# A change to a kernel

A Trainium2 kernel in Tile for eight cores. Each change is traced through the code before it is run; then its result is given, and at the end why.

## The inputs

From the reference program:

~~~python
D_MODEL = 1024
BATCH = 1
SEQ = 1024
DEPTH = 1
CHUNK = 64
N_META = 16
BLOCK = math.gcd(N_META, CHUNK)
N_MIXERS = 2
N_LAYERS_A = (DEPTH + N_MIXERS - 1) // N_MIXERS
N_LAYERS_B = DEPTH // N_MIXERS
EPS = 1e-6
D_FF = 2816
A_HEADS = 8
A_DK = D_MODEL // 2 // A_HEADS
A_DV = D_MODEL // A_HEADS
A_CONV = 4
A_QK = A_HEADS * A_DK
A_V = A_HEADS * A_DV
A_COLS = 2 * A_QK + 2 * A_V + 2 * A_HEADS
B_HEADS = 8
B_DK = 128
B_DV = D_MODEL // B_HEADS
B_F = B_HEADS * B_DK
B_I = B_HEADS * B_DV
B_COLS = 2 * B_F + 2 * B_I
kernel_name = 'hybrid_mlstm_hgrn2_macaron_trunk'
_drawn_inputs = setup_float32
def setup_float32(seed: int = 0) -> dict:
    key = jax.random.key(0)
    ks = jax.random.split(key, 16)
    f32 = jnp.float32
    x = jax.random.normal(ks[0], (BATCH, SEQ, D_MODEL), f32)
    meta_tokens = jax.random.normal(ks[1], (N_META, D_MODEL), f32)
    norm_gains = 1.0 + 0.1 * jax.random.normal(ks[2], (DEPTH, 6, D_MODEL), f32)
    ffn_w_in = jax.random.normal(ks[3], (DEPTH, 2, D_MODEL, 2 * D_FF), f32) * D_MODEL ** -0.5
    ffn_w_out = jax.random.normal(ks[4], (DEPTH, 2, D_FF, D_MODEL), f32) * D_FF ** -0.5
    a_w_in = jax.random.normal(ks[5], (N_LAYERS_A, D_MODEL, A_COLS), f32) * D_MODEL ** -0.5
    a_conv_w = jax.random.normal(ks[6], (N_LAYERS_A, A_CONV, 2 * A_QK), f32) * A_CONV ** -0.5
    a_conv_b = 0.01 * jax.random.normal(ks[7], (N_LAYERS_A, 2 * A_QK), f32)
    i_bias = 0.1 * jax.random.normal(ks[8], (N_LAYERS_A, A_HEADS), f32)
    f_bias_a = jnp.linspace(3.0, 6.0, A_HEADS, dtype=f32)[None, :] + 0.1 * jax.random.normal(ks[9], (N_LAYERS_A, A_HEADS), f32)
    a_gate_b = jnp.concatenate([i_bias, f_bias_a], axis=-1)
    a_w_out = jax.random.normal(ks[10], (N_LAYERS_A, A_V, D_MODEL), f32) * A_V ** -0.5
    b_w_in = jax.random.normal(ks[11], (N_LAYERS_B, D_MODEL, B_COLS), f32) * D_MODEL ** -0.5
    b_f_bias = 0.1 * jax.random.normal(ks[12], (N_LAYERS_B, B_F), f32)
    b_lb_raw = 0.5 * jax.random.normal(ks[13], (DEPTH, B_F), f32)
    b_g_norm = 1.0 + 0.1 * jax.random.normal(ks[14], (N_LAYERS_B, B_I), f32)
    b_w_out = jax.random.normal(ks[15], (N_LAYERS_B, B_I, D_MODEL), f32) * B_I ** -0.5
    return {'x': x, 'meta_tokens': meta_tokens, 'norm_gains': norm_gains, 'ffn_w_in': ffn_w_in,
            'ffn_w_out': ffn_w_out, 'a_w_in': a_w_in, 'a_conv_w': a_conv_w, 'a_conv_b': a_conv_b,
            'a_gate_b': a_gate_b, 'a_w_out': a_w_out, 'b_w_in': b_w_in, 'b_f_bias': b_f_bias,
            'b_lb_raw': b_lb_raw, 'b_g_norm': b_g_norm, 'b_w_out': b_w_out}
def setup_float32(seed=0):
    import zlib
    import numpy as np
    out = dict(_drawn_inputs(seed))
    spreads = {}
    factors = {'a_conv_b': 3.946}
    for name, (base, spread) in spreads.items():
        noise = np.random.default_rng([zlib.crc32(name.encode()), seed]).standard_normal(out[name].shape)
        drawn = base * np.exp(spread * noise) if base else spread * noise
        out[name] = __import__('jax').numpy.asarray(drawn.astype(out[name].dtype))
    for name, factor in factors.items():
        out[name] = (out[name] * factor).astype(out[name].dtype)
    return out
def setup_inputs():
    return {k: jnp.asarray(v).astype(jnp.bfloat16) for k, v in setup_float32(0).items()}
~~~

## The kernel

This version passes the check below. Parts that the changes do not touch are left out, as marked.

~~~python
import contextlib
# ... lines 2 to 7 stand in the diff
ALU = mybir.AluOpType
ET = mybir.EngineType
GROUPS = [list(range(8))]
D = 1024
# ... lines 12 to 17 stand in the diff
    v = ap.unsqueeze(axis)
    shape = list(v.shape)
    shape[axis] = n
    return v.to_broadcast(shape)
def kernel(tc, ins, outs):
    nc = tc.nc
    out = outs[0][0]
    x = ins["x"][0]
    meta = ins["meta_tokens"]
    MT = [128, 128, 96]
    stack = contextlib.ExitStack()
    with stack:
        wp = stack.enter_context(tc.sbuf_pool(name="wp", bufs=1))
        cp = stack.enter_context(tc.sbuf_pool(name="cp", bufs=1))
        actp = stack.enter_context(tc.sbuf_pool(name="actp", bufs=1))
        work = stack.enter_context(tc.sbuf_pool(name="work", bufs=2))
        pp = stack.enter_context(tc.psum_pool(name="pp", bufs=8))
        def bank(name):
            return pp.tile([128, 512], F32, name=name, tag="bank")
        pid = nc.sync.partition_id()
        manual = contextlib.ExitStack()
        manual.enter_context(tc.manual_schedule(engines={ET.PE, ET.Activation, ET.DVE, ET.Pool}))
        ident = cp.tile([128, 128], BF, name="ident")
        identf = cp.tile([128, 128], F32, name="identf")
        ones_d = cp.tile([128, 128], BF, name="ones_d")
        ones_2d = cp.tile([128, 128], BF, name="ones_2d")
        onesf = cp.tile([128, 128], F32, name="onesf")
        eps = cp.tile([128, 1], F32, name="eps")
        mhalf = cp.tile([128, 1], F32, name="mhalf")
        logk = cp.tile([128, 1], F32, name="logk")
        nc.scalar.preload_act_table_set("silu_and_others")
        nc.vector.memset(ones_d[:], 1.0 / D)
        nc.vector.memset(identf[:], 1.0)
        nc.gpsimd.affine_select(identf[:], identf[:], [[-1, 128]], ALU.is_equal, 0.0, base=0, channel_multiplier=1)
        nc.vector.memset(eps[:], EPS)
        nc.vector.memset(mhalf[:], -0.5)
        nc.vector.tensor_copy(ident[:], identf[:])
        nc.vector.memset(ones_2d[:], 2.0 / D)
        nc.vector.memset(onesf[:], 1.0)
        nc.vector.memset(logk[:], math.log(KSCALE))
        recv = [actp.tile([128, 8, 130], BF, name=f"recv{m}") for m in range(3)]
        zr = actp.tile([8, 2, 130], F32, name="zr")
# ... lines 60 to 68 stand in the diff
        def warm(n):
            w = bank("warm")
            for _ in range(n):
                nc.tensor.matmul(w[:, 0:128], lhsT=ones_d[:], rhs=ones_d[:], start=True, stop=True, skip_group_check=True)
        warm(20)
        sstack = stack.enter_context(contextlib.ExitStack())
        sp_ = sstack.enter_context(tc.sbuf_pool(name="startup", bufs=1))
        win0 = sp_.tile([128, 8, 2, 352], BF, name="win0")
        def xtile(name, n=128):
            return sp_.tile([128, 1024], BF, name=name, tag="xt", bufs=8)
# ... lines 79 to 92 left out
        for k in range(4):
            for h in range(2):
                nc.sync.dma_start(out=win0[:, 2 * k:2 * k + 2, h],
                                  in_=wsrc[:, 2 * k:2 * k + 2, h, bass.ds(pid * 352, 352)])
# ... lines 97 to 101 left out
        nc.sync.dma_start(out=xo[:], in_=x[bass.ds(pid * 128, 128), :])
        nc.sync.dma_start(out=xom[0:2], in_=meta[bass.ds(pid * 2, 2), :])
        cw = cp.tile([5, 128], BF, name="cw")
        for half in range(2):
            sl = bass.ds(pid * 64 + 512 * half, 64)
            nc.sync.dma_start(out=cw[0:4, 64 * half:64 * half + 64], in_=ins["a_conv_w"][0, :, sl])
            nc.sync.dma_start(out=cw[4:5, 64 * half:64 * half + 64], in_=ins["a_conv_b"][0:1, sl])
        gb = cp.tile([8, 2], BF, name="gb")
        for g in range(2):
            nc.sync.dma_start(out=gb[:, g:g + 1], in_=ins["a_gate_b"][0, bass.ds(pid + 8 * g, 1)].partition_broadcast(8))
# ... lines 112 to 118 stand in the diff
            last.append(i)
            if len(last) > 3:
                tc.add_manual_dep(
                    i.ins, last[-4].ins.name,
                    mybir.DependencyInfo(mybir.DependencyClass.Sync, mybir.DependencyReason.DATA), reason="depth")
        def unit(name):
            return wp.tile([128, 2048], BF, name=name, tag="W", bufs=NW)
# ... lines 126 to 134 left out
        for c in range(12):
            w = unit(f"ain{c}")[:].rearrange("p (k f) -> p k f", k=8)
            ain.append(w)
            for hf in range(2):
                wload(w[:, 4 * hf:4 * hf + 4], aw[:, 4 * hf:4 * hf + 4, 256 * c:256 * c + 256])
# ... lines 140 to 143 left out
        for q in range(4):
            w = unit(f"aout{q}")[:].rearrange("p (k d) -> p k d", k=2)
            aout.append(w)
# ... lines 147 to 167 left out
        gT = cp.tile([128, 6, 8], F32, name="gT")
# ... lines 169 to 184 left out
        def scale(t, src, n):
# ... lines 186 to 209 left out
        def piece_mm(m, b, pg, pu, k):
            s0, s1 = BL[b]
            n = (s1 - s0) * 130
            M = MT[m]
# ... lines 214 to 218 left out
        def piece_ev(m, b, pg, pu):
            s0, s1 = BL[b]
            n = (s1 - s0) * 130
            M = MT[m]
# ... lines 223 to 298 left out
        def prep_res(res, gain, n, name, eng):
            rg = work.tile([128, 8, 130], BF, name="rg", tag="rg", bufs=1)
            rsq = work.tile([128, 8, 130], BF, name="rsq", tag="rsq", bufs=1)
            eng.tensor_tensor(rsq[:, :, 0:n], res, res, ALU.mult)
            eng.tensor_tensor(rg[:, :, 0:n], res, bc(gain, 2, n), ALU.mult)
            return rg, rsq
        def res_sum(rsq, n):
            sp = bank("sa")
            for d in range(8):
                nc.tensor.matmul(sp[:, 0:n], lhsT=ones_d[:], rhs=rsq[:, d, 0:n], start=(d == 0), stop=(d == 7))
            A = work.tile([128, 130], F32, name="A", tag="A", bufs=1)
            nc.vector.tensor_copy(A[:, 0:n], sp[:, 0:n])
            return A
        def post_norm(mm, ybanks, gy, gu, res, rg, A, n, name):
            ysq = work.tile([128, 8, 130], BF, name="ysq", bufs=1)
            yg = work.tile([128, 8, 130], BF, name="yg", bufs=1)
            yx = work.tile([128, 8, 130], BF, name="yx", bufs=1)
            ygq = work.tile([128, 8, 130], BF, name="ygq", bufs=1)
            ygg = work.tile([128, 8, 130], BF, name="ygg", bufs=1)
            sp = bank("sums")
            sq = bank("sumq")
            def sums(j):
                for d in (2 * j, 2 * j + 1):
                    nc.tensor.matmul(sq[:, 0:n], lhsT=ones_d[:], rhs=ysq[:, d, 0:n],
                                     start=(d == 0), stop=(d == 7), skip_group_check=True)
                for i, (st, src) in enumerate(((ones_2d, yx), (ones_d, ygq))):
                    for d in (2 * j, 2 * j + 1):
                        nc.tensor.matmul(sp[:, n * i:n * i + n], lhsT=st[:], rhs=src[:, d, 0:n],
                                         start=(d == 0 and i == 0), stop=(d == 7), skip_group_check=True)
            t = work.tile([128, 8, 130], BF, name="tt", bufs=1)
            for j, yb in enumerate(ybanks):
                mm(j)
                if j:
# ... lines 332 to 339 stand in the diff
            sums(3)
            warm(42)
            ln = work.tile([128, 130], F32, name="ln")
            r = work.tile([128, 130], BF, name="r")
            nc.scalar.activation(ln[:, 0:n], sq[:, 0:n], AF.Ln, bias=eps[:])
            nc.scalar.activation(r[:, 0:n], ln[:, 0:n], AF.Exp, scale=-0.5)
            s2 = work.tile([128, 130], F32, name="s2")
            nc.vector.tensor_tensor(s2[:, 0:n], r[:, 0:n], sp[:, n:2 * n], ALU.mult)
            nc.vector.tensor_tensor(s2[:, 0:n], s2[:, 0:n], sp[:, 0:n], ALU.add)
            nc.vector.tensor_tensor(s2[:, 0:n], s2[:, 0:n], r[:, 0:n], ALU.mult)
            nc.vector.tensor_tensor(s2[:, 0:n], s2[:, 0:n], A[:, 0:n], ALU.add)
            nc.vector.tensor_scalar(s2[:, 0:n], s2[:, 0:n], 0.0, None, ALU.max)
            ln2 = work.tile([128, 130], F32, name="ln2")
# ... lines 353 to 359 stand in the diff
            for d in range(0, 8, 2):
                nc.vector.tensor_tensor(u[:, d:d + 2], t[:, d:d + 2, 0:n], bc(r2[:, 0:n], 1, 2), ALU.mult)
            h = cp.tile([128, 8, n], BF, name="h" + name)
            def h_fn():
                nc.vector.tensor_tensor(h[:], yg[:, :, 0:n], bc(r[:, 0:n], 1, 8), ALU.mult)
# ... lines 365 to 370 stand in the diff
                yb[d // 2][:, 130 * (d % 2):130 * (d % 2) + 130],
                lhsT=wout1[m][r // 2][:MT[m], r % 2, 128 * d:128 * d + 128], rhs=recv[m][:MT[m], r],
                start=(m == 0 and r == 0 and d % 2 == 0), stop=(m == 2 and r == 7), skip_group_check=True)
        for m in range(2):
            for r in range(8):
                for d in range(8):
                    out1_mm(m, r, d)
            if m == 0:
                rg, rsq = prep_res(xoT[:], gT[:, 2], 130, "1", nc.vector)
                A1 = res_sum(rsq, 130)
        wg = cp.tile([128, 8, 16], BF, name="wg")
        nc.vector.tensor_copy(wg[:].rearrange("p k (h g) -> p k h g", g=2), wgr[:].rearrange("p k (g h) -> p k h g", g=2))
        def out1_last(j):
            for r in range(8):
# ... lines 385 to 411 stand in the diff
                                 rhs=u2[:, k, 0:n], start=(k == 0 and j % 2 == 0), stop=(k == 7), skip_group_check=True)
        gi = mx.tile([8, 130], F32, name="gi")
# ... lines 414 to 457 stand in the diff
            po = 64 * (b // 2)
# ... lines 459 to 552 stand in the diff
        def conv(dst_ps, n, t0):
            for j in range(4):
                nc.tensor.matmul(dst_ps, lhsT=cdiag[:, j], rhs=z[:, t0 + j:t0 + j + n], start=(j == 0), stop=(j == 3))
        sgo = actp.tile([128, 8, 128], BF, name="sgo", tag="sgo")
        def og_part(b):
            ps = bank("og")
            for jj in range(2):
                proj(ps[:, 128 * jj:128 * jj + 128], 8, 2 * b + jj, 128)
            return lambda: nc.scalar.activation(sgo[:, 2 * b:2 * b + 2].rearrange("p a t -> p (a t)"), ps[:, 0:256], AF.Tanh, scale=0.5)
        cps = [bank("cps0"), bank("cps1")]
        cpm = bank("cpm")
        conv(cps[0][:], 512, 16)
        conv(cpm[:, 0:16], 16, 0)
# ... lines 566 to 633 stand in the diff
            c0, c1 = grp[g]
            op = bank("op")
            ops.append(op)
            for c in range(c0, c1):
                o = op[:, 129 * (c - c0):129 * (c - c0) + 129]
                nc.tensor.matmul(o, lhsT=PT[:, c], rhs=v1[:, c], start=(c == c0), stop=False, skip_group_check=True)
                nc.tensor.matmul(o, lhsT=qg[:, c], rhs=Sb[:, c], start=False, stop=True, skip_group_check=True)
        def out_ev(g):
# ... lines 642 to 645 left out
            nc.vector.scalar_tensor_tensor(dv, ov[:, :, 128], -1.0, emm[:, c0:c1], ALU.mult, ALU.max)
            nc.vector.tensor_tensor(dv, dv, ov[:, :, 128], ALU.max)
            nc.vector.reciprocal(dv, dv)
            nc.vector.tensor_tensor(ytok[:, c0:c1], ov[:, :, 0:128], bc(dv, 2, 128), ALU.mult)
        def out_tp(g):
            c0, c1 = grp[g]
            for c in range(c0, c1):
                nc.tensor.transpose(ytpb[:, c], ytok[:, c], ident[:])
            nc.scalar.activation(yT[:, c0:c1], ytpb[:, c0:c1], AF.Copy)
        out_mm(0)
        out_ev(0)
        out_mm(1)
        out_ev(1)
        out_tp(0)
# ... lines 660 to 673 stand in the diff
            nc.vector.tensor_tensor(yo[:, k], yr[:, k], sgo[:, k], ALU.mult)
        ob = [bank(f"ob{j}") for j in range(4)]
        def out_proj(j):
            for k in range(8):
                for d in (2 * j, 2 * j + 1):
                    nc.tensor.matmul(ob[j][:, 128 * (d % 2):128 * (d % 2) + 128], lhsT=aout[k // 2][:, k % 2, 128 * d:128 * d + 128],
                                     rhs=yo[:, k], start=(k == 0 and d % 2 == 0), stop=(k == 7), skip_group_check=True)
        h2_fn, u3 = post_norm(out_proj, ob, gT[:, 3], gT[:, 4], h1[:, :, 0:128], rg, A2, 128, "2")
        nc.scalar.preload_act_table_set("silu_and_others")
        h2 = h2_fn()
        act2 = fx.tile([128, 22, 128], BF, name="act2")
        y2 = [bank("y2a"), bank("y2b")]
        def in2(p):
            pg, pu = bank("pg2"), bank("pu2")
            for k in range(8):
                for f in range(2):
                    for h, ps in ((0, pg), (1, pu)):
                        nc.tensor.matmul(ps[:, 128 * f:128 * f + 128], lhsT=win2[p][k // 4][:, k % 4, h, 128 * f:128 * f + 128],
                                         rhs=u3[:, k], start=(k == 0 and f == 0), stop=(k == 7), skip_group_check=True)
            sg = work.tile([128, 512], BF, name="sg", bufs=3)
            nc.scalar.activation(sg[:, 0:256], pg[:, 0:256], AF.Silu)
            nc.vector.tensor_tensor(act2[:, 2 * p:2 * p + 2].rearrange("p a t -> p (a t)"), sg[:, 0:256], pu[:, 0:256], ALU.mult)
        def out2(p):
            for f in range(2):
                for hf in range(2):
                    nc.tensor.matmul(y2[hf][:], lhsT=act2[:, 2 * p + f], rhs=wout2[p][:, f, 512 * hf:512 * hf + 512],
                                     start=(p == 0 and f == 0), stop=(p == 10 and f == 1))
        h2t = fx.tile([128, 1024], BF, name="h2t")
        nc.vector.tensor_scalar(g5[:], g5[:], 0.5, None, ALU.mult)
        for p in range(11):
            in2(p)
            if p == 2:
                h2p = bank("h2p")
                h2pb = h2p[:].bitcast(BF)
                for k in range(8):
                    nc.tensor.transpose(h2pb[:, 128 * k:128 * k + 128], h2[:, k], ident[:])
                nc.vector.tensor_copy(h2t[:], h2pb)
# ... lines 711 to 714 left out
        ss2 = fx.tile([128, 2], F32, name="ss2")
        rs2 = fx.tile([128, 1], F32, name="rs2")
        fin = fx.tile([128, 1024], BF, name="fin")
        y5 = fx.tile([128, 1024], BF, name="y5")
        for hf in range(2):
            sq = work.tile([128, 1024], BF, name="sq", bufs=1)
            nc.scalar.activation(sq[:, 0:512], y2[hf][:], AF.Square, accum_out=ss2[:, hf:hf + 1])
            nc.vector.tensor_tensor(y5[:, 512 * hf:512 * hf + 512], y2[hf][:], g5[:, 512 * hf:512 * hf + 512], ALU.mult)
        nc.vector.tensor_tensor(rs2[:], ss2[:, 0:1], ss2[:, 1:2], ALU.add)
        nc.scalar.activation(rs2[:], rs2[:], AF.Ln, scale=1.0 / D, bias=eps[:])
        nc.scalar.activation(rs2[:], rs2[:], AF.Exp, scale=-0.5)
# ... lines 726 to 735 stand in the diff
~~~

## The check

Each version is built for the chip and then run in the instruction-level simulator with its race detector on. The run must end, and the outputs must be finite and agree with the reference within bounds. A version can fail by a data race, a semaphore race, a deadlock, NaN or inf, wrong values, a read of memory that it has not written, or a refusal by the build. The simulator fills memory that was never written with NaN and refuses most reads of bytes that still belong to an earlier tile. Tile gives a tile its slot at its first write; tiles of one tag take their slots in the order in which the code first writes them, while other ready work may be reordered; a deadlock over slots is found when the kernel is built. The race detector takes semaphore waits and drains, with what follows from them, as order. Queue order serves between TensorE's matmuls and transposes, except in the row-tile case below; on another engine it does not order a compute instruction's write after an earlier compute instruction's read, whatever the distance. It also counts as data races, when nothing orders them, two engines on one PSUM bank and 32-partition quadrant, reads included; two matmuls from different row tiles of one tiling mode into one bank and quadrant; and two Pool instructions in which different Q7 cores both read or both write the same 16 partitions, the cores being counted from each operand's start partition. A wait on an engine's compute instruction covers its earlier compute instructions. Most reads of SBUF or PSUM bytes last written under another tensor's name are refused, padding included.

## Change 1, to the kernel above

~~~diff
--- before.py
+++ after.py
@@ -2,6 +2,8 @@
 import math
 from concourse import mybir
 import concourse.bass as bass
+from concourse.libnrt import ArmIdentity
+from concourse.replica_groups import get_dma_mask_from_physical
 BF = mybir.dt.bfloat16
 F32 = mybir.dt.float32
 AF = mybir.ActivationFunctionType
@@ -12,6 +14,11 @@
 EPS = 1e-6
 KSCALE = 8.0
 NEG = -1.0e30
+def core_at(arm, logical):
+    return next(a.pa for a in (ArmIdentity(k, n=512) for k in range(512))
+                if a.logical == logical and a.node_id_4 == arm.node_id_4)
+def target(arm):
+    return core_at(arm, arm.logical - arm.logical % 8)
 def input_shard_spec():
     return {}
 def bc(ap, axis, n):
@@ -60,9 +67,10 @@
         zq = actp.tile([128, 8, 130], BF, name="zq")
         vr = actp.tile([128, 8, 130], BF, name="vr")
         yr = actp.tile([128, 8, 128], BF, name="yr")
+        fa = actp.tile([128, 7, 1024], BF, name="fa")
         stack_cc = stack.enter_context(contextlib.ExitStack())
         cc = stack_cc.enter_context(tc.collective(
-            replica_groups=GROUPS, shared_outs=[b[:] for b in (*recv, zr, zq, vr, yr)], sems=7))
+            replica_groups=GROUPS, shared_outs=[b[:] for b in (*recv, zr, zq, vr, yr, fa)], sems=8))
         def exchange(i, dst, src, pattern="R p S f -> S p R f"):
             inc = cc.remote_dma_broadcast_einops(dst, src, remote_sem=cc.sems[i], rearrange=pattern)
             cc.wait_inc(cc.sems[i], inc, acquire=[dst])
@@ -112,7 +120,7 @@
         wgr = cp.tile([128, 8, 16], BF, name="wgr")
         aw = ins["a_w_in"][0].rearrange("(k p) f -> p k f", p=128)
         nc.sync.dma_start(out=wgr[:], in_=aw[:, :, 3072:3088])
-        NW = 23
+        NW = 20
         last = []
         def wload(dst, src):
             i = nc.sync.dma_start(out=dst, in_=src)
@@ -332,8 +340,8 @@
                     sums(j - 1)
                 ds = slice(2 * j, 2 * j + 2)
                 v = yb[:, 0:2 * n].rearrange("p (d t) -> p d t", t=n)
+                nc.scalar.activation(ysq[:, ds, 0:n], v, AF.Square)
                 nc.vector.tensor_tensor(yg[:, ds, 0:n], v, bc(gy[:, ds], 2, n), ALU.mult)
-                nc.scalar.activation(ysq[:, ds, 0:n], v, AF.Square)
                 nc.scalar.activation(ygq[:, ds, 0:n], yg[:, ds, 0:n], AF.Square)
                 nc.vector.tensor_tensor(yx[:, ds, 0:n], yg[:, ds, 0:n], res[:, ds], ALU.mult)
                 nc.vector.tensor_tensor(ygg[:, ds, 0:n], yg[:, ds, 0:n], bc(gu[:, ds], 2, n), ALU.mult)
@@ -353,7 +361,7 @@
             r2 = work.tile([128, 130], BF, name="r2")
             nc.scalar.activation(ln2[:, 0:n], s2[:, 0:n], AF.Ln, bias=eps[:])
             nc.scalar.activation(r2[:, 0:n], ln2[:, 0:n], AF.Exp, scale=-0.5)
-            for d0, d1, eng in ((0, 6, nc.vector), (6, 8, nc.gpsimd)):
+            for d0, d1, eng in ((0, 5, nc.vector), (5, 8, nc.gpsimd)):
                 eng.tensor_tensor(t[:, d0:d1, 0:n], ygg[:, d0:d1, 0:n], bc(r[:, 0:n], 1, d1 - d0), ALU.mult)
                 eng.tensor_tensor(t[:, d0:d1, 0:n], t[:, d0:d1, 0:n], rg[:, d0:d1, 0:n], ALU.add)
             u = cp.tile([128, 8, n], BF, name="u" + name)
@@ -365,6 +373,35 @@
                 nc.vector.tensor_tensor(h[:], h[:], res, ALU.add)
                 return h
             return (h_fn, u)
+        sstack.close()
+        mstack = stack.enter_context(contextlib.ExitStack())
+        mx = mstack.enter_context(tc.sbuf_pool(name="mx", bufs=1, reuse_waits="tile"))
+        cmask = mx.tile([128, 128], BF, name="cmask")
+        nc.gpsimd.memset(cmask[:], 0.0)
+        nc.gpsimd.affine_select(cmask[:], cmask[:], [[1, 128]], ALU.is_ge, -NEG, base=0, channel_multiplier=-1)
+        sup8 = mx.tile([8, 8], F32, name="sup8")
+        nc.gpsimd.memset(sup8[:], 1.0)
+        nc.gpsimd.affine_select(sup8[:], sup8[:], [[1, 8]], ALU.is_gt, 0.0, base=0, channel_multiplier=-1)
+        sel8 = mx.tile([8, 8, 128], BF, name="sel8")
+        nc.vector.tensor_copy(sel8[:], bc(identf[0:8, 0:8], 2, 128))
+        gbf = mx.tile([8, 2], F32, name="gbf")
+        nc.vector.tensor_copy(gbf[:], gb[:])
+        zero8 = mx.tile([128, 130], F32, name="zero8")
+        nc.vector.memset(zero8[:], 0.0)
+        cwp = bank("cwp")
+        cwpb = cwp[:].bitcast(BF)
+        nc.tensor.transpose(cwpb[:, 0:5], cw[:], ident[0:5, 0:5])
+        cwc = mx.tile([128, 5], F32, name="cwc")
+        nc.vector.tensor_copy(cwc[:], cwpb[:, 0:5])
+        cdiag = mx.tile([128, 4, 128], BF, name="cdiag")
+        for j in range(4):
+            nc.vector.tensor_scalar(cdiag[:, j], ident[:], cwc[:, j:j + 1], None, ALU.mult)
+        v1 = mx.tile([128, 8, 129], BF, name="v1")
+        vm = mx.tile([16, 129], BF, name="vm")
+        nc.gpsimd.memset(v1[:, :, 128:129], 1.0)
+        nc.gpsimd.memset(vm[:, 128:129], 1.0)
+        z = mx.tile([128, 3 + 16 + 1024], BF, name="z")
+        nc.vector.memset(z[:, 0:3], 0.0)
         yb = [bank(f"yb{j}") for j in range(4)]
         def out1_mm(m, r, d):
             nc.tensor.matmul(
@@ -385,27 +422,12 @@
                 for d in (2 * j, 2 * j + 1):
                     out1_mm(2, r, d)
         h1_fn, u2 = post_norm(out1_last, yb, g1h, gT[:, 2], xoT[:], rg, A1, 130, "1")
-        sstack.close()
-        mstack = stack.enter_context(contextlib.ExitStack())
-        mx = mstack.enter_context(tc.sbuf_pool(name="mx", bufs=1, reuse_waits="tile"))
         zg_ps = bank("zg")
         for k in range(8):
             nc.tensor.matmul(zg_ps[0:16, 0:130], lhsT=wg[:, k], rhs=u2[:, k], start=(k == 0), stop=(k == 7))
         zg = mx.tile([16, 130], F32, name="zg")
         nc.vector.tensor_copy(zg[:], zg_ps[0:16, 0:130])
         exchange(3, zr[:], zg[:], "R (S g) f -> S R g f")
-        cmask = mx.tile([128, 128], F32, name="cmask")
-        nc.gpsimd.memset(cmask[:], 0.0)
-        nc.gpsimd.affine_select(cmask[:], cmask[:], [[1, 128]], ALU.is_ge, -NEG, base=0, channel_multiplier=-1)
-        sup8 = mx.tile([8, 8], F32, name="sup8")
-        nc.gpsimd.memset(sup8[:], 1.0)
-        nc.gpsimd.affine_select(sup8[:], sup8[:], [[1, 8]], ALU.is_gt, 0.0, base=0, channel_multiplier=-1)
-        sel8 = mx.tile([8, 8, 128], BF, name="sel8")
-        nc.vector.tensor_copy(sel8[:], bc(identf[0:8, 0:8], 2, 128))
-        gbf = mx.tile([8, 2], F32, name="gbf")
-        nc.vector.tensor_copy(gbf[:], gb[:])
-        zero8 = mx.tile([8, 130], F32, name="zero8")
-        nc.vector.memset(zero8[:], 0.0)
         def proj(dst_ps, c0, j, n):
             for k in range(8):
                 nc.tensor.matmul(dst_ps, lhsT=ain[c0 + j // 2][:, k, 128 * (j % 2):128 * (j % 2) + 128],
@@ -414,44 +436,37 @@
         gf = mx.tile([8, 130], F32, name="gf")
         ga = mx.tile([8, 130], F32, name="ga")
         lf = mx.tile([8, 130], F32, name="lf")
-        b_ = mx.tile([8, 130], F32, name="b_")
+        bl = mx.tile([8, 130], F32, name="bl")
+        al = mx.tile([8, 130], F32, name="al")
+        cl = mx.tile([8, 130], F32, name="cl")
+        ap = mx.tile([8, 130], F32, name="ap")
+        mb = mx.tile([8, 128], F32, name="mb")
         off = mx.tile([8, 2], F32, name="off")
-        a_ = mx.tile([8, 130], F32, name="a_")
-        cm = mx.tile([8, 130], F32, name="cm")
-        cmb = mx.tile([8, 128], BF, name="cmb")
+        cx = mx.tile([8, 2], F32, name="cx")
         am = mx.tile([8, 8, 2], F32, name="am")
         dg = mx.tile([8, 2, 8], F32, name="dg")
-        cwc = mx.tile([128, 5], F32, name="cwc")
-        offp = bank("offp")
-        cwpb = offp[:].bitcast(BF)[:, 64:128]
-        def gate_step(i):
-            if i == 1:
-                nc.vector.tensor_scalar(gf[:], zr[:, 1], gbf[:, 1:2], None, ALU.add)
-                nc.vector.scalar_tensor_tensor(ga[:], gf[:], -1.0, gf[:], ALU.mult, ALU.min)
-                nc.scalar.activation(ga[:], ga[:], AF.Exp)
-                nc.scalar.activation(ga[:], ga[:], AF.Ln, bias=onesf[0:8, 0:1])
-                nc.vector.tensor_scalar(gi[:], zr[:, 0], gbf[:, 0:1], None, ALU.add)
-            if i == 2:
-                nc.vector.scalar_tensor_tensor(lf[:], gf[:], 0.0, ga[:], ALU.min, ALU.subtract)
-                nc.vector.tensor_tensor_scan(b_[:, 0:128], lf[:, 0:128], zero8[:, 0:128], 0.0, ALU.add, ALU.add)
-                nc.vector.tensor_tensor_scan(b_[:, 128:130], lf[:, 128:130], zero8[:, 128:130], 0.0, ALU.add, ALU.add)
-            if i == 3:
-                nc.tensor.matmul(offp[0:8, 0:1], lhsT=sup8[:], rhs=b_[:, 127:128], start=True, stop=False, skip_group_check=True)
-                nc.tensor.matmul(offp[0:8, 0:1], lhsT=onesf[0:8, 0:8], rhs=b_[:, 129:130], start=False, stop=True, skip_group_check=True)
-                nc.tensor.matmul(offp[0:8, 1:2], lhsT=sup8[:], rhs=b_[:, 129:130], start=False, stop=True, skip_group_check=True)
-                nc.tensor.transpose(cwpb[:, 0:5], cw[:], ident[0:5, 0:5])
-                nc.vector.tensor_copy(off[:], offp[0:8, 0:2])
-                nc.vector.tensor_scalar(b_[:, 0:128], b_[:, 0:128], off[:, 0:1], None, ALU.add)
-                nc.vector.tensor_scalar(b_[:, 128:130], b_[:, 128:130], off[:, 1:2], None, ALU.add)
-                nc.vector.tensor_tensor(a_[:], gi[:], b_[:], ALU.subtract)
-                nc.vector.tensor_tensor_scan(cm[:, 0:128], a_[:, 0:128], a_[:, 0:128], NEG, ALU.max, ALU.max)
-                nc.vector.tensor_tensor_scan(cm[:, 128:130], a_[:, 128:130], a_[:, 128:130], NEG, ALU.max, ALU.max)
-                nc.vector.tensor_copy(cmb[:], cm[:, 0:128])
-                nc.vector.tensor_tensor(am[:], bc(a_[:, 128:130], 1, 8), bc(identf[0:8, 0:8], 2, 2), ALU.mult)
-                nc.vector.tensor_scalar(dg[:, 0], identf[0:8, 0:8], cm[:, 127:128], None, ALU.mult)
-                nc.vector.tensor_scalar(dg[:, 1], identf[0:8, 0:8], cm[:, 129:130], None, ALU.mult)
+        Es = mx.tile([128, 16], F32, name="Es")
+        Ej = mx.tile([8, 8], F32, name="Ej")
+        Ec = mx.tile([8, 1], F32, name="Ec")
+        Mr = mx.tile([8, 128], BF, name="Mr")
+        Gr = mx.tile([8, 128], BF, name="Gr")
+        col = mx.tile([128, 8], F32, name="col")
+        amc = mx.tile([16, 1], F32, name="amc")
+        ws = mx.tile([128, 8], F32, name="ws")
+        wsm = mx.tile([16, 1], F32, name="wsm")
+        dec = mx.tile([128, 8], F32, name="dec")
+        emm = mx.tile([128, 8], F32, name="emm")
+        W = mx.tile([128, 8, 128], BF, name="W")
+        G = mx.tile([64, 8, 128], BF, name="G")
+        id8 = identf[0:8, 0:8]
+        E = Es[:, 7:16]
+        def copy(eng, dst, src):
+            if eng is nc.scalar:
+                nc.scalar.activation(dst, src, AF.Copy)
+            else:
+                eng.tensor_copy(dst, src)
         zs = actp.tile([128, 8, 130], BF, name="zs", tag="act0")
-        for b in range(4):
+        def qk_part(b):
             ps = bank("qk")
             for jj in range(2):
                 proj(ps[:, 130 * jj:130 * jj + 130], 0, 2 * b + jj, 130)
@@ -459,94 +474,87 @@
             h0 = 4 * (b % 2)
             for odd in range(2):
                 src = ps[64 * odd:64 * odd + 64, 0:260].rearrange("p (j t) -> p j t", t=130)
-                dst = zs[po:po + 64, h0 + odd:h0 + odd + 3:2]
-                if odd:
-                    nc.scalar.activation(dst, src, AF.Copy)
-                else:
-                    nc.vector.tensor_copy(dst, src)
-            gate_step(b)
-        exchange(4, zq[:], zs[:])
+                copy(nc.scalar if odd else nc.vector, zs[po:po + 64, h0 + odd:h0 + odd + 3:2], src)
         vs = actp.tile([128, 8, 130], BF, name="vs", tag="act1")
-        def v_part(b):
+        def v_part(b, eng):
             ps = bank("vp")
             for jj in range(2):
                 proj(ps[:, 130 * jj:130 * jj + 130], 4, 2 * b + jj, 130)
-            dst, src = vs[:, 2 * b:2 * b + 2], ps[:, 0:260].rearrange("p (j t) -> p j t", t=130)
-            if b == 1:
-                nc.scalar.activation(dst, src, AF.Copy)
-            else:
-                nc.vector.tensor_copy(dst, src)
-        v_part(0)
-        v_part(1)
+            copy(eng, vs[:, 2 * b:2 * b + 2], ps[:, 0:260].rearrange("p (j t) -> p j t", t=130))
+        qk_part(0)
+        nc.vector.tensor_scalar(gf[:], zr[:, 1], gbf[:, 1:2], None, ALU.add)
+        nc.vector.scalar_tensor_tensor(ga[:], gf[:], -1.0, gf[:], ALU.mult, ALU.min)
+        nc.scalar.activation(ga[:], ga[:], AF.Exp)
+        nc.scalar.activation(ga[:], ga[:], AF.Ln, bias=onesf[0:8, 0:1])
+        qk_part(1)
+        nc.vector.tensor_scalar(gi[:], zr[:, 0], gbf[:, 0:1], None, ALU.add)
+        nc.vector.scalar_tensor_tensor(lf[:], gf[:], 0.0, ga[:], ALU.min, ALU.subtract)
+        nc.vector.tensor_tensor_scan(bl[:, 0:128], lf[:, 0:128], zero8[0:8, 0:128], 0.0, ALU.add, ALU.add)
+        nc.vector.tensor_tensor_scan(bl[:, 128:130], lf[:, 128:130], zero8[0:8, 128:130], 0.0, ALU.add, ALU.add)
+        qk_part(2)
+        nc.vector.tensor_tensor(al[:], gi[:], bl[:], ALU.subtract)
+        nc.vector.tensor_tensor_scan(cl[:, 0:128], al[:, 0:128], al[:, 0:128], NEG, ALU.max, ALU.max)
+        nc.vector.tensor_tensor_scan(cl[:, 128:130], al[:, 128:130], al[:, 128:130], NEG, ALU.max, ALU.max)
+        offp = bank("offp")
+        nc.tensor.matmul(offp[0:8, 0:1], lhsT=sup8[:], rhs=bl[:, 127:128], start=True, stop=False, skip_group_check=True)
+        nc.tensor.matmul(offp[0:8, 0:1], lhsT=onesf[0:8, 0:8], rhs=bl[:, 129:130], start=False, stop=True, skip_group_check=True)
+        nc.tensor.matmul(offp[0:8, 1:2], lhsT=sup8[:], rhs=bl[:, 129:130], start=False, stop=True, skip_group_check=True)
+        qk_part(3)
+        exchange(4, zq[:], zs[:])
+        nc.vector.tensor_copy(off[:], offp[0:8, 0:2])
+        nc.vector.tensor_tensor(cx[:], cl[:, 127:130:2], off[:], ALU.subtract)
+        nc.vector.tensor_tensor(dg[:], bc(id8, 1, 2), bc(cx[:], 2, 8), ALU.mult)
+        nc.vector.tensor_scalar(ap[:, 0:128], al[:, 0:128], off[:, 0:1], None, ALU.subtract)
+        nc.vector.tensor_scalar(ap[:, 128:130], al[:, 128:130], off[:, 1:2], None, ALU.subtract)
+        nc.vector.tensor_tensor(am[:], bc(ap[:, 128:130], 1, 8), bc(id8, 2, 2), ALU.mult)
+        v_part(0, nc.scalar)
         ep = bank("ep")
-        nc.tensor.matmul(ep[:, 0:16], lhsT=onesf[0:8, :], rhs=dg[:].rearrange("p a b -> p (a b)"), start=True, stop=True)
+        nc.tensor.matmul(ep[:, 0:8], lhsT=onesf[0:8, :], rhs=dg[:, 1], start=True, stop=True, skip_group_check=True)
+        nc.tensor.matmul(ep[:, 8:16], lhsT=onesf[0:8, :], rhs=dg[:, 0], start=True, stop=True, skip_group_check=True)
+        nc.vector.tensor_tensor_scan(Es[:], ep[:, 0:16], zero8[:, 0:16], 0.0, ALU.max, ALU.max)
+        nc.vector.scalar_tensor_tensor(Ej[:], E[0:8, 0:8], 1.0, id8, ALU.mult, ALU.mult, accum_out=Ec[:])
+        nc.vector.tensor_scalar(Mr[:], cl[:, 0:128], off[:, 0:1], Ec[:], ALU.subtract, ALU.max)
+        nc.vector.scalar_tensor_tensor(mb[:], bl[:, 0:128], off[:, 0:1], Mr[:], ALU.add, ALU.add)
+        nc.scalar.activation(Gr[:], Mr[:], AF.Exp, scale=-1.0, bias=Ec[:])
+        v_part(1, nc.scalar)
         colp = bank("colp")
-        colb = bank("colb")
-        nc.tensor.transpose(colp[:, 0:8], a_[:, 0:128], identf[0:8, 0:8])
-        nc.tensor.transpose(colp[:, 8:16], b_[:, 0:128], identf[0:8, 0:8])
+        nc.tensor.transpose(colp[:, 0:8], ap[:, 0:128], identf[0:8, 0:8])
+        nc.tensor.transpose(colp[:, 8:16], mb[:], identf[0:8, 0:8])
         nc.tensor.matmul(colp[0:16, 32:33], lhsT=am[:].rearrange("p a b -> p (a b)"), rhs=onesf[0:8, 0:1], start=True, stop=True, skip_group_check=True)
-        colbb = colb[:].bitcast(BF)
-        nc.tensor.transpose(colbb[:, 0:8], cmb[:], ident[0:8, 0:8])
-        mps = []
+        nc.vector.tensor_copy(col[:], colp[:, 0:8])
+        nc.vector.tensor_copy(amc[:], colp[0:16, 32:33])
+        nc.vector.tensor_tensor(ws[:], col[:], E[:, 1:9], ALU.subtract)
+        nc.vector.tensor_tensor(wsm[:], amc[:], E[0:16, 0:1], ALU.subtract)
+        nc.vector.tensor_tensor(dec[:], E[:, 0:8], E[:, 1:9], ALU.subtract)
+        nc.scalar.activation(emm[:], colp[:, 8:16], AF.Exp, scale=-1.0, bias=logk[:])
         for hf in range(2):
             mp = bank("mp")
-            mps.append(mp)
+            nc.tensor.matmul(mp[:], lhsT=ident[:], rhs=bc(cmask[:], 1, 4), start=True, stop=False, skip_group_check=True)
             for c in range(4):
-                nc.tensor.matmul(mp[:, 128 * c:128 * c + 128], lhsT=sel8[:, 4 * hf + c], rhs=cmb[:],
-                                 start=(c == 0), stop=True, skip_group_check=True)
-        cb8 = mx.tile([128, 16], F32, name="cb8")
-        nc.vector.tensor_copy(cb8[:], ep[:, 0:16])
-        E = mx.tile([128, 9], F32, name="E")
-        nc.vector.reduce_max(E[:, 0:1], cb8[:, 8:16], axis=mybir.AxisListType.X)
-        nc.vector.tensor_scalar(E[:, 0:1], E[:, 0:1], 0.0, None, ALU.max)
-        nc.vector.tensor_tensor_scan(E[:, 1:9], cb8[:, 0:8], cb8[:, 0:8], E[:, 0:1], ALU.max, ALU.max)
-        M = mx.tile([128, 8, 128], F32, name="M")
-        Mm = mx.tile([128, 8, 128], F32, name="Mm")
-        W = mx.tile([128, 8, 128], BF, name="W")
-        G = mx.tile([64, 8, 128], BF, name="G")
-        gd = mx.tile([64, 8, 128], F32, name="gd")
-        col = mx.tile([128, 24], F32, name="col")
-        amc = mx.tile([16, 1], F32, name="amc")
-        ws = mx.tile([128, 8], F32, name="ws")
-        wsm = mx.tile([16, 1], F32, name="wsm")
-        dec = mx.tile([128, 8], F32, name="dec")
-        emm = mx.tile([128, 8], F32, name="emm")
-        acol, bcol, ccol = col[:, 0:8], col[:, 8:16], col[:, 16:24]
-        for hf in range(2):
-            hs = slice(4 * hf, 4 * hf + 4)
-            nc.vector.tensor_tensor(M[:, hs], mps[hf][:].rearrange("p (c t) -> p c t", c=4), bc(E[:, hs], 2, 128), ALU.max)
-            nc.gpsimd.tensor_tensor(Mm[:, hs], M[:, hs], bc(cmask[:], 1, 4), ALU.add)
+                nc.tensor.matmul(mp[:, 128 * c:128 * c + 128], lhsT=sel8[:, 4 * hf + c], rhs=Mr[:],
+                                 start=False, stop=True, skip_group_check=True)
+            for c in range(4):
+                nc.scalar.activation(W[:, 4 * hf + c], mp[:, 128 * c:128 * c + 128], AF.Exp, scale=-1.0,
+                                     bias=col[:, 4 * hf + c:4 * hf + c + 1])
             if hf == 0:
-                nc.vector.tensor_copy(col[:, 0:16], colp[:, 0:16])
-                nc.vector.tensor_copy(col[:, 16:24], colbb[:, 0:8])
-                nc.vector.tensor_copy(amc[:], colp[0:16, 32:33])
-                nc.vector.tensor_tensor(ws[:], acol, E[:, 1:9], ALU.subtract)
-                nc.vector.tensor_tensor(wsm[:], amc[:], E[0:16, 0:1], ALU.subtract)
-                nc.vector.tensor_tensor(dec[:], E[:, 0:8], E[:, 1:9], ALU.subtract)
-                nc.vector.tensor_tensor(emm[:], ccol, E[:, 0:8], ALU.max)
-                nc.vector.tensor_tensor(emm[:], emm[:], bcol, ALU.add)
                 nc.scalar.activation(ws[:], ws[:], AF.Exp)
                 nc.scalar.activation(wsm[:], wsm[:], AF.Exp)
                 nc.scalar.activation(dec[:], dec[:], AF.Exp)
-                nc.scalar.activation(emm[:], emm[:], AF.Exp, scale=-1.0, bias=logk[:])
-            nc.vector.tensor_tensor(gd[:, hs], bc(E[0:64, hs], 2, 128), M[0:64, hs], ALU.subtract)
-            for c in range(4 * hf, 4 * hf + 4):
-                nc.scalar.activation(W[:, c], Mm[:, c], AF.Exp, scale=-1.0, bias=col[:, c:c + 1])
-            nc.scalar.activation(G[:, hs], gd[:, hs], AF.Exp)
-            v_part(2 + hf)
         nc.scalar.preload_act_table_set("silu_and_others")
+        v_part(2, nc.vector)
+        v_part(3, nc.vector)
         exchange(5, vr[:], vs[:])
-        h1 = h1_fn()
-        rg, rsq = prep_res(h1[:, :, 0:128], gT[:, 4], 128, "2", nc.gpsimd)
-        nc.vector.tensor_copy(cwc[:], cwpb[:, 0:5])
-        cdiag = mx.tile([128, 4, 128], BF, name="cdiag")
-        for j in range(4):
-            nc.vector.tensor_scalar(cdiag[:, j], ident[:], cwc[:, j:j + 1], None, ALU.mult)
-        z = mx.tile([128, 3 + 16 + 1024], BF, name="z")
-        nc.vector.memset(z[:, 0:3], 0.0)
         nc.vector.tensor_copy(z[:, 3:19].rearrange("p (r j) -> p r j", j=2), zq[:, :, 128:130])
         for hf in range(2):
             nc.vector.tensor_copy(z[:, 19 + 512 * hf:531 + 512 * hf].rearrange("p (r t) -> p r t", r=4), zq[:, 4 * hf:4 * hf + 4, 0:128])
+        for hf in range(2):
+            gp = bank("gp")
+            for c in range(4):
+                nc.tensor.matmul(gp[0:64, 128 * c:128 * c + 128], lhsT=sel8[:, 4 * hf + c, 0:64], rhs=Gr[:],
+                                 start=(c == 0), stop=True, skip_group_check=True)
+            nc.vector.tensor_copy(G[:, 4 * hf:4 * hf + 4].rearrange("p c t -> p (c t)"), gp[0:64, :])
+        h1 = h1_fn()
+        rg, rsq = prep_res(h1[:, :, 0:128], gT[:, 4], 128, "2", nc.gpsimd)
         qT = mx.tile([64, 8, 128], BF, name="qT")
         kT = mx.tile([64, 16 + 1024], BF, name="kT")
         qg = mx.tile([64, 8, 128], BF, name="qg")
@@ -566,68 +574,89 @@
         conv(cps[1][:], 512, 528)
         for hf in range(2):
             nc.scalar.activation(kT[:, 16 + 512 * hf:528 + 512 * hf], cps[hf][64:128], AF.Silu, bias=cwc[64:128, 4:5])
-            nc.scalar.activation(qT[:, 4 * hf:4 * hf + 4].rearrange("p c t -> p (c t)"), cps[hf][0:64], AF.Silu, bias=cwc[0:64, 4:5])
             if hf == 0:
                 nc.scalar.activation(kT[:, 0:16], cpm[64:128, 0:16], AF.Silu, bias=cwc[64:128, 4:5])
+            nc.scalar.activation(qT[:, 4 * hf:4 * hf + 4].rearrange("p c t -> p (c t)"), cps[hf][0:64], AF.Silu, bias=cwc[0:64, 4:5])
         og0 = og_part(0)
-        v1 = mx.tile([128, 8, 129], BF, name="v1")
-        vm = mx.tile([16, 129], BF, name="vm")
         vmt = mx.tile([128, 16], BF, name="vmt")
-        nc.gpsimd.memset(v1[:, :, 128:129], 1.0)
-        nc.gpsimd.memset(vm[:, 128:129], 1.0)
+        kw = mx.tile([128, 8, 64], BF, name="kw")
+        kwm = mx.tile([16, 64], BF, name="kwm")
+        PT = mx.tile([128, 8, 128], BF, name="PT")
+        S = [mx.tile([64, 129], F32, name=f"S{c}") for c in range(8)]
+        Sb = mx.tile([64, 8, 129], BF, name="Sb")
+        ktp = bank("ktp")
+        ktpb = ktp[:].bitcast(BF)
+        def kt_part(hf):
+            for c in range(4 * hf, 4 * hf + 4):
+                nc.tensor.transpose(ktpb[:, 64 * c:64 * c + 64], kT[:, 16 + 128 * c:144 + 128 * c], ident[0:64, 0:64])
+        def kw_part(hf):
+            hs = slice(4 * hf, 4 * hf + 4)
+            nc.vector.tensor_tensor(kw[:, hs], ktpb[:, 256 * hf:256 * hf + 256].rearrange("p (c f) -> p c f", c=4), bc(ws[:, hs], 2, 64), ALU.mult)
+        def score(hf):
+            sp = bank("sp")
+            for c in range(4 * hf, 4 * hf + 4):
+                nc.tensor.matmul(sp[:, 128 * (c % 4):128 * (c % 4) + 128], lhsT=kT[:, 16 + 128 * c:144 + 128 * c], rhs=qT[:, c],
+                                 start=(c % 4 == 0), stop=True, skip_group_check=True)
+            return sp
+        def pt_part(hf, sp):
+            hs = slice(4 * hf, 4 * hf + 4)
+            nc.vector.tensor_tensor(PT[:, hs], sp[:].rearrange("p (c t) -> p c t", c=4), W[:, hs], ALU.mult)
+        def qg_part(hf):
+            hs = slice(4 * hf, 4 * hf + 4)
+            nc.vector.tensor_tensor(qg[:, hs], qT[:, hs], G[:, hs], ALU.mult)
+        dps = []
+        def dview(i):
+            return dps[i // 3][0:64, 129 * (i % 3):129 * (i % 3) + 129]
+        def delta(c):
+            i = c + 1
+            if i % 3 == 0:
+                dps.append(bank("dp"))
+            lhsT, rhs = (kwm[:], vm[:]) if c < 0 else (kw[:, c], v1[:, c])
+            nc.tensor.matmul(dview(i), lhsT=lhsT, rhs=rhs, start=(i % 3 == 0), stop=True, skip_group_check=True)
+        def state(c):
+            if c == 0:
+                nc.vector.tensor_copy(S[0][:], dview(0))
+            else:
+                nc.vector.scalar_tensor_tensor(S[c][:], S[c - 1][:], dec[0:64, c - 1:c], dview(c), ALU.mult, ALU.add)
+            nc.scalar.activation(Sb[:, c], S[c][:], AF.Copy)
+        kt_part(0)
+        nc.tensor.transpose(ktpb[0:16, 512:576], kT[:, 0:16], ident[0:64, 0:64])
+        kw_part(0)
+        nc.vector.tensor_scalar(kwm[:], ktpb[0:16, 512:576], wsm[:], None, ALU.mult)
         nc.vector.tensor_copy(vmt[:].rearrange("p (r j) -> p r j", j=2), vr[:, :, 128:130])
         vtp = bank("vtp")
         vtpb = vtp[:].bitcast(BF).rearrange("p (c f) -> p c f", c=8)
-        kw = mx.tile([128, 8, 64], BF, name="kw")
-        kwm = mx.tile([16, 64], BF, name="kwm")
-        PT = mx.tile([128, 8, 128], BF, name="PT")
-        ktp = bank("ktp")
-        ktpb = ktp[:].bitcast(BF)
-        sps = []
-        for hf in range(2):
-            hs = slice(4 * hf, 4 * hf + 4)
-            for c in range(4 * hf, 4 * hf + 4):
-                nc.tensor.transpose(ktpb[:, 64 * c:64 * c + 64], kT[:, 16 + 128 * c:144 + 128 * c], ident[0:64, 0:64])
-            if hf == 0:
-                nc.tensor.transpose(ktpb[0:16, 512:576], kT[:, 0:16], ident[0:64, 0:64])
-                for c in range(8):
-                    nc.tensor.transpose(vtpb[:, c], vr[:, c, 0:128], ident[:])
-                vtm = bank("vtm")
-                vtmb = vtm[:].bitcast(BF)
-                nc.tensor.transpose(vtmb[0:16, 0:128], vmt[:], ident[:])
-            sp = bank("sp")
-            sps.append(sp)
-            for c in range(4):
-                cc_ = 4 * hf + c
-                nc.tensor.matmul(sp[:, 128 * c:128 * c + 128], lhsT=kT[:, 16 + 128 * cc_:144 + 128 * cc_], rhs=qT[:, cc_],
-                                 start=(c == 0), stop=True, skip_group_check=True)
-            nc.vector.tensor_tensor(kw[:, hs], ktpb[:, 256 * hf:256 * hf + 256].rearrange("p (c f) -> p c f", c=4), bc(ws[:, hs], 2, 64), ALU.mult)
-            if hf == 0:
-                nc.vector.tensor_scalar(kwm[:], ktpb[0:16, 512:576], wsm[:], None, ALU.mult)
-                nc.vector.tensor_copy(v1[:, :, 0:128], vtpb)
-                nc.vector.tensor_copy(vm[:, 0:128], vtmb[0:16, 0:128])
-            nc.vector.tensor_tensor(PT[:, hs], sps[hf][:].rearrange("p (c t) -> p c t", c=4), W[:, hs], ALU.mult)
-            nc.vector.tensor_tensor(qg[:, hs], qT[:, hs], G[:, hs], ALU.mult)
-        S = [mx.tile([64, 129], F32, name=f"S{c}") for c in range(8)]
-        Sb = mx.tile([64, 8, 129], BF, name="Sb")
+        for c in range(8):
+            nc.tensor.transpose(vtpb[:, c], vr[:, c, 0:128], ident[:])
+        vtm = bank("vtm")
+        vtmb = vtm[:].bitcast(BF)
+        nc.tensor.transpose(vtmb[0:16, 0:128], vmt[:], ident[:])
+        nc.scalar.activation(v1[:, :, 0:128], vtpb, AF.Copy)
+        nc.vector.tensor_copy(vm[:, 0:128], vtmb[0:16, 0:128])
+        sp0 = score(0)
+        pt_part(0, sp0)
+        kt_part(1)
+        sp1 = score(1)
+        for c in range(-1, 3):
+            delta(c)
         og0()
-        dps = [bank("dp0"), bank("dp1"), bank("dp2")]
-        def dview(i):
-            return dps[i // 3][0:64, 129 * (i % 3):129 * (i % 3) + 129]
-        nc.tensor.matmul(dview(0), lhsT=kwm[:], rhs=vm[:], start=True, stop=True, skip_group_check=True)
-        for c in range(7):
-            nc.tensor.matmul(dview(c + 1), lhsT=kw[:, c], rhs=v1[:, c], start=((c + 1) % 3 == 0), stop=True, skip_group_check=True)
-        nc.vector.tensor_copy(S[0][:], dview(0))
-        nc.scalar.activation(Sb[:, 0], S[0][:], AF.Copy)
-        for c in range(7):
-            nc.vector.scalar_tensor_tensor(S[c + 1][:], S[c][:], dec[0:64, c:c + 1], dview(c + 1), ALU.mult, ALU.add)
-            nc.scalar.activation(Sb[:, c + 1], S[c + 1][:], AF.Copy)
+        kw_part(1)
+        state(0)
+        qg_part(0)
+        state(1)
+        pt_part(1, sp1)
+        state(2)
+        for c in range(3, 7):
+            delta(c)
+        state(3)
+        qg_part(1)
+        for c in range(4, 8):
+            state(c)
         yT = actp.tile([128, 8, 128], BF, name="yT", tag="act0")
         ytok = mx.tile([128, 8, 128], BF, name="ytok")
         ytp = bank("ytp")
         ytpb = ytp[:].bitcast(BF).rearrange("p (c t) -> p c t", c=8)
         den = mx.tile([128, 8], F32, name="den")
-        og_part(1)()
         grp = [(0, 3), (3, 6), (6, 8)]
         ops = []
         def out_mm(g):
@@ -660,14 +689,16 @@
         out_mm(2)
         out_ev(2)
         out_tp(1)
-        og_part(2)()
+        og1 = og_part(1)
         out_tp(2)
         exchange(6, yr[:], yT[:])
+        og1()
+        og_part(2)()
         og_part(3)()
+        A2 = res_sum(rsq, 128)
         mstack.close()
         fx = stack.enter_context(tc.sbuf_pool(name="fx", bufs=1, reuse_waits="tile"))
         nc.vector.tensor_scalar(sgo[:], sgo[:], 0.5, 0.5, ALU.mult, ALU.add)
-        A2 = res_sum(rsq, 128)
         nc.scalar.preload_act_table_set("natural_log_exp_and_others")
         yo = actp.tile([128, 8, 128], BF, name="yo", tag="act1")
         for k in range(8):
@@ -726,10 +757,17 @@
         for hf in range(2):
             sl = slice(512 * hf, 512 * hf + 512)
             nc.vector.scalar_tensor_tensor(fin[:, sl], y5[:, sl], rs2[:], h2t[:, sl], ALU.mult, ALU.add)
-        stack_cc.close()
-        fa = fx.tile([128, 8, 1024], BF, name="fa")
-        with tc.collective(replica_groups=GROUPS, shared_outs=[fa[:]], sems=1) as cc:
-            inc = cc.remote_dma_broadcast_einops(fa[:], fin[:], remote_sem=cc.sems[0], repeat="R p f -> S p R f")
-            cc.wait_inc(cc.sems[0], inc, acquire=[fa[:]])
-        nc.sync.dma_start(out=out.rearrange("(r p) d -> p r d", p=128), in_=fa[:])
+        ones = [r for r in range(1, 8)]
+        for arm in tc.SwitchCoreId([ET.Pool]):
+            rank = arm.logical % 8
+            if rank:
+                to = target(arm)
+                cc.remote_dma(fa[:, rank - 1], fin[:], remote_sem=cc.sems[7], pid=to.pnc, routing_id=to.rid,
+                              dma_engine_mask=get_dma_mask_from_physical(arm.pa.phys, to.phys))
+            else:
+                me = arm.logical
+                inc = sum(get_dma_mask_from_physical(core_at(arm, me + r).phys, arm.pa.phys).bit_count() for r in ones)
+                cc.wait_inc(cc.sems[7], inc, acquire=[fa[:]])
+        nc.sync.dma_start(out=out[0:128, :], in_=fin[:])
+        nc.sync.dma_start(out=out[128:1024, :].rearrange("(r p) d -> p r d", p=128), in_=fa[:])
         manual.close()
~~~

### Trace

1. Hunks in order.
 - Two imports; `core_at` and `target`.
 - `fa` [128,7,1024] bf16 moves into `actp` and `shared_outs`; `sems=8`; `NW` 23 to 20.
 - `post_norm`: the Square of `v` goes before the gain multiply; the Pool share of `t` grows from 2 to 3 blocks.
 - `sstack.close()`, the `mx` pool and its constants move ahead of `yb`. `cmask` becomes bf16, `zero8` gets 128 partitions, and a `cwp` bank is added.
 - Gate: `bl`, `al`, `cl`, `ap`, `Es`, `Ec`, `Mr`, `Gr`; masks go through PSUM `mp`, and `G` through `gp`.
 - State section: `kt_part`, `score`, `delta`, `state`, reordered `og`.
 - Tail: `A2` before `mstack.close()`; the final broadcast becomes sends to one core.

2. Space. `fa` costs 7*1024*2 = 14336 B and three units give back 3*4096 = 12288 B, so the standing pools grow by 2048 B. `M`, `Mm` and `gd` leave `mx` (3*4096 B), and the old `fa` leaves `fx` (16384 B). The startup pool is partly unseen, so its total cannot be formed.

3. Units. Can 20 slots deadlock? units aside, the later loads of `ain` and those of `aout` wait for earlier units, whose readers are the `out1_mm` matmuls. Those readers need `recv`, not `ain`. A later load therefore waits on work that precedes its own consumers, and no printed consumer closes a cycle. Some load lines are left out.

4. Early `sstack.close()`. Does anything after it read startup tiles? The printed startup tiles are `win0` and `xt`. Lines below read `recv`, `wout1`, `xoT`, `gT`, `g1h` and `wgr`. `xoT` was already read by `h1_fn` after the old close, so it likely lies outside that pool. The allocation of `g1h` is left out.

5. `mx` constants. `cw` (DMA) is transposed into `cwp`, copied to `cwc`, then feeds `cdiag`, each write ahead of its read. `v1[:, :, 128:129]` and `vm[:, 128:129]` are set by Pool; columns 0:128 come later from `vtpb` and `vtmb`. `z[:, 0:3]` is zeroed, and 3:19 and 19:1043 come from `zq`. All bytes are covered.

6. Square and the gain multiply both read one `yb` bank from ACT and DVE. They are accesses to a tile, so the framework orders the same-bank pair; swapping them changes only which is first. The `t` split 0:5 and 5:8 covers 8 blocks, all operands SBUF, which Pool may access.

7. Gate algebra. Previously b = bl+off and a = gi-b, so a = al-off and cm = cl-off. `cl[:, 127:130:2]` takes columns 127 and 129, paired with off 0 and 1. `dg[:, 1]` (meta) goes to `ep[:, 0:8]` and `dg[:, 0]` to 8:16. The scan starts at 0 with running max: Es[7] is the meta maximum floored at 0, and Es[15] includes all eight ranks. `E = Es[:, 7:16]` thus equals the old E, nine columns. The second `start=True` clears bits only; the Trainium skill's PSUM page says the data remain.

8. `Ec`: `E[0:8,0:8]*id8` leaves one nonzero per row, and a summed accumulator yields E of that rank. `Mr = max(cl-off, Ec)` is bf16. Does rounding break the normalisation? W uses a-Mr, Gr uses Ec-Mr, and `mb = bl+off+Mr`; all three take the same rounded value, so the factor cancels in numerator and denominator.

9. Mask in PSUM. The first matmul writes all 512 columns of `mp` from `cmask` with start set; four accumulating matmuls add row `4*hf+c` of `Mr` through `sel8`. For c=0 columns are 0:128, for c=3 they are 384:512. Blocked cells hold about 1e30 and exp(-1e30+a) gives 0; allowed cells hold M. Identity zeros times 1e30 are 0, so no inf appears. `gp` broadcasts `Gr` to 64 partitions, its first matmul setting start; later columns meet clear bits and overwrite.

10. Banks, eight slots. `offp` is written before `qk_part(3)` and read soon after. In the state section the open banks before `og0` are og, ktp, vtp, vtm, sp0, sp1, dp0 and dp1: exactly eight if none has been released. Can dp1 wait on og? It is the eighth, and `cps0`, `cps1`, `cpm` release after ACT's Silu calls, which need no later PE work. dp2 comes at c=5 (i=6), after `og0()` and `kw_part(1)` free og and ktp. No cycle: `vm` and the `v1` copy depend only on earlier transposes. At the output, three `op`, `ytp` and og1 make five.

11. State. `delta(-1)` starts dp0, i=1 and 2 use columns 129 and 258, i=3 starts dp1, i=6 starts dp2. `state(2)` reads `dview(2)` after `delta(1)`; `state(7)` reads i=7 from `delta(6)`. `kw_part(1)` precedes `delta(4)` in the code, and `pt_part` precedes `out_mm`. Every `Sb[:, c]` is written, c = 0..7. `dec` is exp(E_c-E_{c+1}), as before.

12. Exchanges. `zr` is waited for before `gf`; `zq` is sent after `qk_part(3)` and read after `vr` is sent; `vs` blocks 0..3 all precede exchange 5. Every core has the same order, so no core waits for data its peer withholds. `og1` reads its bank after exchange 6 is queued; nothing in exchange 6 depends on it.

13. Final gather. Rank 0 waits for the sum over r=1..7 of mask bit counts on `cc.sems[7]`, whose only incrementers are those seven sends. Rank r writes `fa[:, r-1]`; the output puts it at row 128*r, and `fin` goes at rows 0:128. Nothing earlier touches `fa` on rank 0, so no remote write meets an older reader. The computed increment relies on one count per engine, consistent with the mask given to the send.

14. Other ranks. They also run `nc.sync.dma_start(out=out[128:1024, ...], in_=fa[:])` although nothing lands in their `fa`. Their rows 128.. would be NaN fill and rows 0:128 another slice. Is this an error? It is if every core's output is compared or if a DMA read of unwritten bytes is refused. `fa` has its own `actp` bytes, held from the start, so no earlier tile owns them. The printed lines do not say which core's output counts; `target` shows the whole result intended on the group's first core, where the assembly is complete.

15. Weighing. The riskiest access is the read of `fa`: on rank 0 `cc.wait_inc(cc.sems[7], inc, acquire=[fa[:]])` closes it; on ranks 1 to 7 it stays open, with NaN as the likely symptom if examined. The bank counts, gate algebra and ordering close. The forecast is a pass, with the unwritten `fa` as the main doubt.

Verdict before the run: it passes the check (chance of passing: 62 in 100).

### Result

The version read memory that it had not written, or went out of bounds.

~~~text
concourse.bass_interp.WorkerFailure: Worker process crashed during simulation: 2 (exit code 1), 3 (exit code 1), 4 (exit code 1), 5 (exit code 1), 6 (exit code 1), 7 (exit code 1), 8 (exit code 1)
Worker 2 raised RuntimeError: Attempt to read data for sbuf tensor fa_138 (id: 21) accessed memory that's uninitialized
(The other workers' errors are in this exception's `raised`, and on stderr.)
~~~

## Trying a fix

Step 14 found this. The read of `fa` that workers 2 to 8 refuse is likely `in_=fa[:]` of the last DMA, on ranks 1 to 7; only rank 0 receives. The repair can confine that read to rank 0's arm, where `cc.wait_inc` acquires `fa`.

~~~diff
--- before.py
+++ after.py
@@ -769,5 +769,5 @@
                 inc = sum(get_dma_mask_from_physical(core_at(arm, me + r).phys, arm.pa.phys).bit_count() for r in ones)
                 cc.wait_inc(cc.sems[7], inc, acquire=[fa[:]])
+                nc.gpsimd.dma_start(out=out[128:1024, :].rearrange("(r p) d -> p r d", p=128), in_=fa[:])
         nc.sync.dma_start(out=out[0:128, :], in_=fin[:])
-        nc.sync.dma_start(out=out[128:1024, :].rearrange("(r p) d -> p r d", p=128), in_=fa[:])
         manual.close()
~~~

Ranks 1 to 7 no longer read `fa`. On rank 0 the DMA stands in the arm that announces the count, so it waits for all seven sends, and the switch already runs on Pool, which may issue DMAs. No space changes. The main risk is that rows 128 to 1023 of `out` stay unwritten on the other cores and the check may want them; a fault in the gate or state section may also still be hidden. Chance of passing: 72 in 100.

The patched version passed the check.

The pass confirms that ranks 1 to 7 need no read of `fa`, and that the check does not need rows 128 to 1023 of their `out`; it was not run on a chip. The patch cures the fault and keeps the gather. It gives up the sync queue for this DMA; the rows on ranks 1 to 7 had already lost their source in change 1. The message prints the `fa` error for Worker 2 alone. `out[0:128, :]` is still written on every core.

## Why change 1 failed

The rule that decides is in the check's own text: a version fails by reading memory that it has not written. A wait orders bytes that arrive; padding the arms' count at the join may delay a read but supplies no bytes. Before the change the broadcast filled `fa` on every core, so the same unconditional DMA was sound.

On a chip the old code would likely copy leftover SBUF bytes into rows that the check does not compare, while the first core's result is unaffected by this read; not run.

The trace in hindsight. Step 14 found the exact line and the exact cores, then left it conditional: "if a DMA read of unwritten bytes is refused". The check's text had already settled that. Which core's output counts was beside the point for this read.

Step 15 then ranked a certain failure as the "main doubt". Steps 14 and 15 named NaN as its symptom, though the read itself is refused.

Step 13, on the increment of one count per engine in the mask, holds: the patched version keeps the same sum and passed.

To carry over. When a broadcast to all cores is replaced by sends to one core, check every read of the receive buffer that stands outside the per-core arms, and find what writes it on each core that only sends.
